# Two-layer decoder step: gated feed-forward, convolution, linear recurrence, memory attention, norms

A Trainium2 kernel in raw Bass, and a series of changes to it. Each change is traced through the code, then its result is given.

The kernel runs two layers, each with a gated feed-forward stage, a mixing stage of convolution, recurrence and memory attention, and a second feed-forward stage, and each stage ends in a layer norm. SP streams numbered weight blocks into the two slots of `raw`; ScalarE rounds each half-block (each quarter of block 0) into `whi`, VectorE writes the remainder into `wlo`, and TensorE forms each of their products as three matmuls into `ps`. For a norm, TensorE sums tiles of `y` and `sq` against `ones` (filled with 1/D) into banks 4 and 5, ScalarE copies the mean out, and VectorE centres and scales `y`, except that TensorE centres the last two pairs in the final norm. GpSimd prepares constants, loads parameters, states and caches, and stores the memory keys and values. The engines are ordered only by counting semaphores, chiefly `raw_full`, `hi_ready`, `lo_ready`, `pe_half` and `drained` for the weight stream.

## The inputs

The reference program's inputs, by name, type and shape:

~~~text
x_prompt: float32 [1, 256, 1024]
x_sample: float32 [8, 4, 1024]
cache_mem_k: float32 [2, 8, 256, 4, 128]
cache_mem_v: float32 [2, 8, 256, 4, 128]
state_conv: float32 [2, 8, 2, 512]
state_lru_conv: float32 [2, 8, 3, 512]
state_lru_h: float32 [2, 8, 512]
mem_prompt: float32 [1, 256, 1024]
ln1_g: float32 [2, 1024]
ln1_b: float32 [2, 1024]
ln2_g: float32 [2, 1024]
ln2_b: float32 [2, 1024]
ln3_g: float32 [2, 1024]
ln3_b: float32 [2, 1024]
ffn1_wg: float32 [2, 1024, 2816]
ffn1_wu: float32 [2, 1024, 2816]
ffn1_wd: float32 [2, 2816, 1024]
ffn2_wg: float32 [2, 1024, 2816]
ffn2_wu: float32 [2, 1024, 2816]
ffn2_wd: float32 [2, 2816, 1024]
w_in: float32 [2, 1024, 6144]
conv_w: float32 [2, 3, 512]
conv_out: float32 [2, 512, 1024]
lru_conv_w: float32 [2, 4, 512]
lru_conv_b: float32 [2, 512]
lru_wa: float32 [2, 8, 64, 64]
lru_ba: float32 [2, 512]
lru_wx: float32 [2, 8, 64, 64]
lru_bx: float32 [2, 512]
lru_lambda: float32 [2, 512]
lru_out: float32 [2, 512, 1024]
w_k_mem: float32 [2, 1024, 512]
w_v_mem: float32 [2, 1024, 512]
att_out: float32 [2, 512, 1024]
w_o: float32 [2, 1024, 1024]
~~~

## The kernel

This version passes the check below. Parts that the changes do not touch are left out, as marked.

~~~python
from contextlib import ExitStack
import concourse.bass as bass
from concourse import mybir
F32 = mybir.dt.float32
F32R = mybir.dt.float32r
ALU = mybir.AluOpType
ACT = mybir.ActivationFunctionType
AX_X = mybir.AxisListType.X
P = 128
HEAD = 128
BC = 256
GELU_C = 0.7978845608028654
GELU_A = 0.044715
ATANH_TERMS = 9
PITCH, SHIFT = 352, 24
WARM_NARROW, WARM_WIDE = 8, 8
ENDS_ON_ACT = 5
PAIRS_ON_DVE = 2
TANH_TABLES = "exp_and_others"
LN_TABLES = "natural_log_exp_and_others"
ROW_NAMES = ("ln1_g", "ln1_b", "ln2_g", "ln2_b", "ln3_g", "ln3_b", "conv_w", "lru_conv_w", "lru_conv_b",
             "lru_ba", "lru_bx", "lru_lambda")
FILLS = (((("k", 0, 0), ("k", 0, 1), ("v", 0, 0), ("v", 0, 1)), (("k", 1, 0),), (("k", 1, 1),)),
         ((("v", 1, 0), ("v", 1, 1)), (), ()))
def halves(K):
    cut = 4 if K > 4 else 2
    return ((0, cut), (cut, K))
class Plan:
# ... lines 29 to 49 left out
    def fills_done(self, l, kind):
        return self.done[l, kind]
    def old_half(self, n, h):
        cut = halves(self.size[n - 2])[0][1]
        return int(halves(self.size[n])[h][1] > cut)
class Order:
    def __init__(self, eng, sem):
        self.eng, self.sem, self.k = eng, sem, 0
    def did(self, ins):
        ins.then_inc(self.sem, 1)
        self.k += 1
        return self.k
    def need(self, k):
        self.eng.wait_ge(self.sem, k)
    def last(self):
        self.need(self.k)
def hybrid_decoder_step(nc, I, O, dims):
    L, NS, TS, TP, M, D, FF, CK, LK, AH = dims
    T = TP + NS * TS
    DC = LW = D // 2
    KD = D // P
    KB = DC // P
    KF = FF // P
    NT = TP // P
    MT = M // P
    assert LW == DC == AH * HEAD and TP == M == BC and KF % 2 == 0 and KD == 8 and KB == 4 and L == len(FILLS)
    ALPHA = (2.0 * L) ** 0.25
    EPS = 1e-5
    SCALE = HEAD ** -0.5
    CG, LG_ = CK - 1 + TS, LK - 1 + TS
    CX, LX = CK - 1 + TP + NS * CG, LK - 1 + TP + NS * LG_
    CO, LO = CX - (CK - 1), LX - (LK - 1)
    CS, LS = TP + CK - 1, TP + LK - 1
    DK = (8, 8, KF - 16)
    PAIRS_F, PAIRS_D = KF // 2, KD // 2
    plan = Plan(L, KF, KB)
    NB = len(plan.size)
# ... lines 87 to 90 left out
    NPR = r
    NSC, NSL = NS * (CK - 1), NS * (LK - 1)
    NST = NSC + NSL + NS
    C_PC, C_PL, C_PH = 0, CK - 1, CK - 1 + LK - 1
    C_SC = C_PH + 1
    C_SL = C_SC + NSC
    C_SH = C_SL + NSL
    NCOL = C_SH + NS
    with ExitStack() as ctx:
        def sb(name, shape, dt=F32):
            return ctx.enter_context(nc.sbuf_tensor(name, shape, dt))
        def sem(name):
            return ctx.enter_context(nc.semaphore(name))
# ... lines 104 to 112 left out
        hh = sb("hh", [P, KF, T], F32R)
        hl = sb("hl", [P, KF, T], F32R)
        kt = sb("kt", [P, AH, M])
        vt = sb("vt", [P, MT, AH * HEAD])
        ident = sb("ident", [P, P])
        ones = sb("ones", [P, P])
        minus = sb("minus", [P, P])
        bd = sb("bd", [P, 2, KB, P])
        pts = sb("pts", [P, L, NPR])
        sts = sb("sts", [P, L, KB, NST])
        der = sb("der", [P, 8, KB])
        eps = sb("eps", [P, 3])
        junk = sb("junk", [P, 2])
# ... lines 126 to 128 left out
        KV, BATCH = AH * M, NS // 2
        kv_more = sb("kv_more", [P, 2, KV])
        POOL_WORDS = 2 * KB * LX + 2 * KB * T + KB * T * 2 + KB * CX + 2 * KB * LX
        pool = sb("pool", [P, POOL_WORDS])
        def view(at, *dims):
            n = 1
            for d in dims:
                n *= d
            v = pool[:, at:at + n]
            assert at + n <= POOL_WORDS
            if len(dims) == 2:
                v = v.rearrange("p (a b) -> p a b", a=dims[0])
            elif len(dims) == 3:
                v = v.rearrange("p (a b c) -> p a b c", a=dims[0], b=dims[1])
            return v
# ... lines 144 to 169 left out
        GROUP = NS * TS
        SPREAD = NS * AH * GROUP
# ... lines 172 to 185 left out
        lnv = view(a, T); a += T
        rstd = view(a, T); a += T
        mem = view(a, KD, M); a += KD * M
        raw_first = view(a, 2, T + 2); a += 2 * (T + 2)
        memh, meml = hh[:, 0:KD, 0:M], hl[:, 0:KD, 0:M]
        ps = ctx.enter_context(nc.psum_tensor("ps", [P, 8, 512], F32))
        raw_full = [[sem(f"raw_full{s}{h}") for h in range(2)] for s in range(2)]
        first_in = [sem("first_in0"), sem("first_in1"), sem("first_in2")]
        second_in = sem("second_in")
        first_hi, first_lo = sem("first_hi"), sem("first_lo")
        warm_ready = sem("warm_ready")
        hi_ready, lo_ready, pe_half, drained = sem("hi_ready"), sem("lo_ready"), sem("pe_half"), sem("drained")
        x_in = [sem("x_in0"), sem("x_in1"), sem("x_in2"), sem("x_in3")]
# ... lines 199 to 203 left out
        der_exp, der_abs = sem("der_exp"), sem("der_abs")
        ffn_tanh, ffn_hi, h_ready = sem("ffn_tanh"), sem("ffn_hi"), sem("h_ready")
        summed, sq_ready, stats_psum = sem("summed"), sem("sq_ready"), sem("stats_psum")
        mean_ready, msq_ready, var_ready, rstd_ready = sem("mean_ready"), sem("msq_ready"), sem("var_ready"), sem("rstd_ready")
        centred, normed, y_last = sem("centred"), sem("normed"), sem("y_last")
        fill_out = sem("fill_out")
        minus_ready, centred_psum = sem("minus_ready"), sem("centred_psum")
        gy_hi, gy_ready, scaled_first, first_ready = (
            sem("gy_hi"), sem("gy_ready"), sem("scaled_first"), sem("first_ready"))
        tile_done, y_tail = sem("tile_done"), sem("y_tail")
        dve_order = sem("dve_order")
        a_full, a_hi, conv_done = sem("a_full"), sem("a_hi"), sem("conv_done")
        xc_ready, bd_psum, bd_tanh = sem("xc_ready"), sem("bd_psum"), sem("bd_tanh")
# ... lines 217 to 222 left out
        qz_zero, qz_ready, s_negmax, s_exp, s_prob, spt_psum, pz_zero, pz_ready, sov_ready, so_psum = (
            sem("qz_zero"), sem("qz_ready"), sem("s_negmax"), sem("s_exp"), sem("s_prob"), sem("spt_psum"),
            sem("pz_zero"), sem("pz_ready"), sem("sov_ready"), sem("so_psum"))
        sc_psum, p_negmax, p_exp, p_prob, prt_psum, prt_ready = (
            sem("sc_psum"), sem("p_negmax"), sem("p_exp"), sem("p_prob"), sem("prt_psum"), sem("prt_ready"))
        pv_psum, c_hi, c_ready = sem("pv_psum"), sem("c_hi"), sem("c_ready")
        def centre_bank(k):
            return k - 4 if k < 6 else k
        block = ctx.enter_context(nc.Block())
        def samples(v, start, width, lo, hi):
            return v[:, :, start:start + NS * width].rearrange("p k (b w) -> p k b w", w=width)[:, :, :, lo:hi]
        def own_columns(v):
            step = AH * GROUP + TS
            return bass.AP(v.tensor, v.offset, [v.ap[0], [step, NS], [GROUP, AH], [1, TS]])
        def tokens(v):
            return v[:, :, TP:T].rearrange("p k (b w) -> p k b w", w=TS)
        def fill_source(f):
            kind, l, c = f
            return I["w_k_mem" if kind == "k" else "w_v_mem"][l, c]
        def gap(q):
            return plan.fills[q]
        def gains(l, ln):
            r = ROWS[f"ln{ln + 1}_g"]
            return pts[:, l, r:r + 2 * KD].rearrange("p (c k) -> p k c", c=2)
        splits = [q for q in range(3 * L) if gap(q)]
        def third(n, q):
            return n + (4 if gap(q) else 3)
        def z_number(l, j):
            fills = len(gap(3 * l))
            return plan.at[l]["Z"] - fills + j + min(j, fills)
        def z_blocks(l):
            fills = gap(3 * l)
            for j in range(12):
                yield z_number(l, j), j, None
                if j < len(fills):
                    yield fills[j][0], None, fills[j][1]
        @block.sync
        def _(sp):
            def load_half(n, s, h, src, old):
                k0, k1 = halves(src.shape[1])[h]
                sp.wait_ge(lo_ready, 2 * (n - 2) + 1 + old)
                sp.dma_start(raw[:, s, k0:k1, :], src[:, k0:k1, :]).then_inc(raw_full[s][h], 16)
            def load(n, s, src):
                for h in range(2):
                    load_half(n, s, h, src, max(h, plan.old_half(n, h)))
            def fills(gap):
                for n, f in gap:
                    load(n, n % 2, fill_source(f))
            for l in range(L):
                at = plan.at[l]
                def ffn(k, f0, d0, gap):
                    if l == 0 and k == 1:
                        src = I["ffn1_wg"][0, 0]
                        for c, full in enumerate((*first_in, raw_full[0][1])):
                            sp.dma_start(raw[:, 0, 2 * c:2 * c + 2, :], src[:, 2 * c:2 * c + 2, :]).then_inc(full, 16)
                        src = I["ffn1_wu"][0, 0]
                        for (k0, k1), full in zip(halves(KD), (second_in, raw_full[1][1])):
                            sp.dma_start(raw[:, 1, k0:k1, :], src[:, k0:k1, :]).then_inc(full, 16)
                    else:
                        n = f0 - len(gap)
                        load(n, n % 2, I[f"ffn{k}_wg"][l, 0])
                        fills(gap)
                        load(f0 + 1, (f0 + 1) % 2, I[f"ffn{k}_wu"][l, 0])
                    with sp.Fori(1, PAIRS_F) as i:
                        for s, w in enumerate((f"ffn{k}_wg", f"ffn{k}_wu")):
                            src = I[w][l, bass.ds(i, 1)].rearrange("o p k n -> p (o k) n")
                            for h in range(2):
                                load_half(f0 + 2 * i + s, (f0 + s) % 2, h, src, h)
                    for b in range(3 * PAIRS_D):
                        j, c = divmod(b, 3)
                        load(d0 + b, (d0 + b) % 2, I[f"ffn{k}_wd"][l, j][:, 8 * c:8 * c + DK[c], :])
                ffn(1, at["F1"], at["D1"], gap(3 * l - 1) if l else ())
                for n, j, f in z_blocks(l):
                    load(n, n % 2, I["w_in"][l, j] if f is None else fill_source(f))
                for b, w in enumerate(("conv_out", "lru_out", "att_out")):
                    for i in range(PAIRS_D):
                        n = at["B"] + 8 * b + 2 * i
                        load(n, n % 2, I["w_in"][l, 12 + 4 * b + i])
                        load(n + 1, (n + 1) % 2, I[w][l, i])
                for j in range(PAIRS_D):
                    load(at["O"] + j, (at["O"] + j) % 2, I["w_o"][l, j])
                ffn(2, at["F2"], at["D2"], gap(3 * l + 1))
            for p in range(PAIRS_D):
                sp.wait_ge(x_full, KD * (3 * L - 1) + min(2 * p + 2, ENDS_ON_ACT))
                if 2 * p + 2 > ENDS_ON_ACT:
                    sp.wait_ge(y_last, 2 * p + 2 - ENDS_ON_ACT)
                sp.dma_start(O["y"][:, 2 * p:2 * p + 2, :], x[:, 2 * p:2 * p + 2, :]).then_inc(y_out, 16)
            sp.wait_ge(k_out, 16 * L)
            sp.wait_ge(v_out, 16 * L)
            sp.wait_ge(col_out, 16 * L)
            sp.wait_ge(y_out, 16 * PAIRS_D)
        @block.gpsimd
        def _(pool_e):
            g = nc.gpsimd
            g.memset(ident[:, :], 0.0).then_inc(consts, 1)
            pool_e.wait_ge(consts, 1)
            g.affine_select(out=ident[:, :], in_=ident[:, :], compare_op=ALU.not_equal, fill=1.0, base=0,
                            pattern=[[-1, P]], channel_multiplier=1).then_inc(consts, 1)
            g.memset(ones[:, :], 1.0 / D).then_inc(consts, 1)
            for i, c in enumerate((4.0, 2.0, 4.0)):
                g.memset(eps[:, i:i + 1], EPS * c * c).then_inc(consts, 1)
            g.memset(junk[:, :], 1.0).then_inc(consts, 1)
            g.memset(bd[:, :, :, :], 0.0).then_inc(bd_zero, 1)
            pool_e.wait_ge(bd_zero, 1)
            pool_e.wait_ge(x_ready, KD)
            g.dma_start(pts[:, :, :], I["params"]).then_inc(pts_in, 16)
            pool_e.wait_ge(h_ready, 3)
            g.dma_start(sts[:, :, :, :], I["states"]).then_inc(sts_in, 16)
            g.dma_start(mem[:, :, :], I["mem"]).then_inc(mem_in, 16)
            for l in range(L):
                if l > 0:
                    pool_e.wait_ge(bd_psum, l * 8)
                for j, w in enumerate(("lru_wa", "lru_wx")):
                    for e in range(2):
                        h = P // 2
                        g.dma_start(bd[e * h:(e + 1) * h, j, :, e * h:(e + 1) * h],
                                    I[w][l].rearrange("(k e) a b -> e a k b", e=2)[e]).then_inc(bd_in, 16)
                pool_e.wait_ge(fill_out, plan.fills_done(l, "k"))
                g.dma_start(O["p_mem_k"][l], kt[:, :, :]).then_inc(k_out, 16)
                pool_e.wait_ge(fill_out, plan.fills_done(l, "v"))
                g.dma_start(O["p_mem_v"][l], vt[:, :, :]).then_inc(v_out, 16)
                for b in range(2 * NS):
                    if b == 2:
                        pool_e.wait_ge(conv_done, l + 1)
                    if b >= BATCH:
                        pool_e.wait_ge(kv_used, l * (2 * NS) + b - BATCH + 1)
                    cache = I["cache_k" if b < NS else "cache_v"][l, b % NS]
                    g.dma_start(kv[b % BATCH], cache).then_inc(kv_in[b % BATCH], 16)
                    if b == BATCH - 1:
                        g.memset(qz_flat, 0.0).then_inc(qz_zero, 1)
                    if b == NS + BATCH - 1:
                        pool_e.wait_ge(p_prob, l * AH + 1)
                        for t in pz_flat:
                            g.memset(t, 0.0).then_inc(pz_zero, 1)
                if l + 1 < L:
                    pool_e.wait_ge(kv_used, (l + 1) * (2 * NS))
                    g.dma_start(mem[:, :, :], I["mem"]).then_inc(mem_in, 16)
                pool_e.wait_ge(col_ready, l + 1)
                g.dma_start(O["cols"][l], cols[:, l]).then_inc(col_out, 16)
            g.memset(minus[:, :], 0.0).then_inc(minus_ready, 1)
            pool_e.wait_ge(minus_ready, 1)
            g.affine_select(out=minus[:, :], in_=minus[:, :], compare_op=ALU.not_equal, fill=-1.0, base=0,
                            pattern=[[-1, P]], channel_multiplier=1).then_inc(minus_ready, 1)
        @block.tensor
        def _(pe):
            mm = nc.tensor.matmul
            pe.wait_ge(consts, 7)
            pe.wait_ge(warm_ready, 1)
            for cols in (8,) * WARM_NARROW + (BC,) * WARM_WIDE:
                mm(ps[:, 7, 0:cols], hh[:, KF - 1, 0:P], hh[:, KF - 1, 0:cols], start=True, stop=True)
            def products(out, wh, wl, mh, ml, start, stop):
                mm(out, wh, mh, start=start, stop=False)
                mm(out, wh, ml, start=False, stop=False)
                return mm(out, wl, mh, start=False, stop=stop)
            def stream(n, s, K, operand, bank, start=True, stop=True, ready=None):
                for h, (k0, k1) in enumerate(halves(K)):
                    pe.wait_ge(lo_ready, 2 * n + h + 1)
                    for k in range(k0, k1):
                        if ready is not None:
# ... lines 382 to 388 left out
            def first_blocks(n):
                for s, k in ((s, k) for s in range(2) for k in range(KD)):
# ... lines 391 to 394 left out
                    if s == 0 and k % 2 == 0:
                        pe.wait_ge(lo_ready if k % 4 else first_lo, k // 4 + 1)
                    for h, (k0, _) in enumerate(halves(KD)):
                        if s == 1 and k == k0:
                            pe.wait_ge(lo_ready, 2 * (n + s) + h + 1)
                    for t in range(2):
                        out = ps[:, 2 * s + t, 0:T]
# ... lines 402 to 411 left out
            def early_block(n, q, blocks, behind_first):
                s = n % 2
                pe.wait_ge(drained, n - blocks)
                for h, (k0, k1) in enumerate(halves(KD)):
                    pe.wait_ge(lo_ready, 2 * n + h + 1)
                    for k in range(k0, k1):
                        pe.wait_ge(gy_ready, (KD + 1) * q + k + 2)
                        for t in range(2):
                            c = slice(t * P, (t + 1) * P)
                            last = products(ps[:, t, 0:T + 2], whi[:, s, k, c], wlo[:, s, k, c],
                                            xh_wide[:, k, 0:T + 2], xl_wide[:, k, 0:T + 2], k == 0, k == KD - 1)
                        if k == 0:
                            behind_first()
                    last.then_inc(pe_half, 1)
            def first_of_x(n, q):
                stream(n, n % 2, KD, x_tiles, 2, ready=lambda k: pe.wait_ge(x_ready, KD * (q + 1) + k + 1))
            def x_tiles(k):
                return xh[:, k, :], xl[:, k, :]
            def h_tiles(first):
                return lambda k: (hh[:, first + k, :], hl[:, first + k, :])
            def fill(n, f):
                s, bank = n % 2, 6
                pe.wait_ge(fill_out, plan.index[n])
                for h, (k0, k1) in enumerate(halves(KD)):
                    pe.wait_ge(lo_ready, 2 * n + h + 1)
                    for k in range(k0, k1):
                        for t in range(2):
                            out, c = ps[:, bank + t, 0:BC], slice(t * P, (t + 1) * P)
                            if f[0] == "k":
                                last = products(out, whi[:, s, k, c], wlo[:, s, k, c], memh[:, k, :], meml[:, k, :],
                                                k == 0, k == KD - 1)
                            else:
                                last = products(out, memh[:, k, c], meml[:, k, c], whi[:, s, k, :], wlo[:, s, k, :],
                                                k == 0, k == KD - 1)
                    last.then_inc(pe_half, 1)
            def centre(k, n):
                if k < KD - 2:
                    pe.wait_ge(drained, n - 2)
                elif k == KD - 2:
                    pe.wait_ge(y_tail, 3 * L)
                else:
                    pe.wait_ge(drained, n + 1)
                mm(ps[:, centre_bank(k), 0:T], ident[:, :], y[:, k, :], start=True, stop=False)
            def last_block(n, K, operand, bank, start, l, ln, blocks):
                q, s, fills = 3 * l + ln, n % 2, gap(3 * l + ln)
                def stat(kind, tile, first=False, last=False):
                    return mm(ps[:, 4 + kind, 0:T], ones[:, :], tile, start=first, stop=last)
                cut = halves(K)[0][1]
                for t in range(2):
                    for k in range(K):
                        if t == 0 and k in (0, cut):
                            pe.wait_ge(lo_ready, 2 * n + (k > 0) + 1)
                        if t == 1 and k == K - 1:
                            for kind in range(2):
                                pe.wait_ge(summed, 8 * q + 7 + kind)
                                stat(kind, sums[:, kind, 0, :], first=True)
                        mh, ml = operand(k)
                        c = slice(t * P, (t + 1) * P)
                        i = products(ps[:, bank + t, 0:T], whi[:, s, k, c], wlo[:, s, k, c], mh, ml,
                                     start and k == 0, k == K - 1)
                        if t == 1 and k in (cut - 1, K - 1):
                            i.then_inc(pe_half, 1)
                    if t == 0:
                        i.then_inc(tile_done, 1)
                def stats():
                    pe.wait_ge(drained, n + 1)
                    stat(0, y[:, KD - 1, :], last=True).then_inc(stats_psum, 1)
                    pe.wait_ge(sq_ready, 5 * q + 5)
                    stat(1, sq[:, 1, :], last=True).then_inc(stats_psum, 1)
                if q == 3 * L - 1:
                    pe.wait_ge(minus_ready, 2)
                    centre(2 * PAIRS_ON_DVE, n)
                    stats()
                    for k in range(2 * PAIRS_ON_DVE, KD, 2):
                        if k > 2 * PAIRS_ON_DVE:
                            centre(k, n)
                        centre(k + 1, n)
                        pe.wait_ge(mean_ready, q + 1)
                        for e in range(2):
                            mm(ps[:, centre_bank(k + e), 0:T], minus[:, :], mean[:, :],
                               start=False, stop=True).then_inc(centred_psum, 1)
                    return
                early_block(n + 1, q, blocks, stats)
                if fills:
                    pe.wait_ge(mem_lo, 2 * (splits.index(q) + 1))
                    fill(*fills[0])
            for l in range(L):
                at = plan.at[l]
                def ffn(f, f0, d0, ln):
                    def pair(i):
                        for s in range(2):
                            n = f0 + 2 * i + s
                            pe.wait_ge(drained, n - 1)
                            stream(n, (f0 + s) % 2, KD, x_tiles, 2 * s)
                    if l + f == 0:
                        first_blocks(f0)
                    else:
                        first_of_x(f0 + 1, 3 * l + 2 * f - 1)
                    with pe.Fori(0, PAIRS_F // 2) as i:
                        pair(2 * i + 1)
                        pair(2 * i + 2)
                    for b in range(3 * PAIRS_D):
                        j, c = divmod(b, 3)
                        n = d0 + b
                        if c == 0:
                            pe.wait_ge(drained, d0 + (-1, 0, 3, 6)[j])
                        pe.wait_ge(h_ready, l * (2 * PAIRS_F) + f * PAIRS_F + (8 * c + DK[c]) // 2)
                        if b < 3 * PAIRS_D - 1:
                            stream(n, n % 2, DK[c], h_tiles(8 * c), 2 * (j % 2), start=c == 0, stop=c == 2)
                        else:
                            last_block(n, DK[c], h_tiles(8 * c), 2 * (j % 2), False, l, ln, 3)
                ffn(0, at["F1"], at["D1"], 0)
                def lru_gates(r):
                    pe.wait_ge(xc_ready, l * KB + 2 * r + 2)
                    pe.wait_ge(bd_in, (l + 1) * 64)
                    pe.wait_ge(fill_out, plan.fills_done(0, "v") if l == 0 else plan.fills_done(1, "v"))
                    if r:
                        pe.wait_ge(bd_tanh, l * 8 + 4)
                    for k in range(2):
                        for j in range(2):
                            mm(ps[:, 4 + 2 * k + j, 0:LO], bd[:, j, 2 * r + k, :], xc[:, 2 * r + k, 0:LO],
                               start=True, stop=True).then_inc(bd_psum, 1)
                Z, B = at["Z"], at["B"]
                for n, j, f in tuple(z_blocks(l))[1 + bool(gap(3 * l)):]:
# ... lines 536 to 544 left out
                def cached(b):
                    pe.wait_ge(kv_in[b % BATCH], 16 * (l * (2 * NS // BATCH) + b // BATCH + 1))
# ... lines 547 to 623 left out
                def sample_outputs(k):
                    if k == KD // 2:
                        pe.wait_ge(sov_ready, l + 1)
                        nc.tensor.transpose(ps[:, 6, HEAD:HEAD + P], sov[:, :], ident[:, :]).then_inc(so_psum, 1)
                for i in range(PAIRS_D):
                    gate(2, i, sample_outputs if i == 0 else None)
# ... lines 630 to 646 left out
        def _(act):
            s_ = nc.scalar
            def split(n, s, k0, k1):
                s_.copy(whi[:, s, k0:k1, :], raw[:, s, k0:k1, :]).then_inc(hi_ready, 1)
            def hi(n, h):
                k0, k1 = halves(plan.size[n])[h]
                act.wait_ge(raw_full[n % 2][h], 16 * (n // 2 + h))
                act.wait_ge(pe_half, 2 * (n - 2) + 1 + plan.old_half(n, h))
                split(n, n % 2, k0, k1)
            for c in range(PAIRS_D):
                s_.dma_start(x[:, 2 * c:2 * c + 2, :], I["x"][:, 2 * c:2 * c + 2, :]).then_inc(x_in[c], 16)
            for c in range(PAIRS_D):
                p = slice(2 * c, 2 * c + 2)
                act.wait_ge((*first_in, raw_full[0][1])[c], 16)
                s_.copy(whi[:, 0, p, :], raw[:, 0, p, :]).then_inc(hi_ready if c % 2 else first_hi, 1)
                act.wait_ge(x_in[c], 16)
                s_.copy(xh[:, p, :], x[:, p, :]).then_inc(xh_ready, 2)
            for (k0, k1), full in zip(halves(KD), (second_in, raw_full[1][1])):
                act.wait_ge(full, 16)
                split(1, 1, k0, k1)
            def load_ln():
                s_.preload_act_table_set(LN_TABLES)
            act.wait_ge(consts, 7)
            for l in range(L):
                at = plan.at[l]
                def ffn(f, f0, d0, ln):
                    q, s = 3 * l + ln, f0 % 2
                    def pair(i, first_of_stage):
                        n = f0 + 2 * i
                        def hi_next(e, h):
                            k0, k1 = halves(KD)[h]
                            act.wait_ge(raw_full[(s + e) % 2][h], 16 * ((f0 + 2 + e) // 2 + h) + 16 * i)
                            act.wait_ge(pe_half, 2 * (n + e) + 1 + h)
                            split(n + 2 + e, (s + e) % 2, k0, k1)
                        def gate_tanh_():
                            s_.activation(th[:, :, :], ps[:, 0:2, 0:T], ACT.Tanh, scale=0.5).then_inc(ffn_tanh, 1)
                        if first_of_stage:
                            act.wait_ge(first_ready, 2 * (q - ln + (0 if f == 0 else 2)))
                            s_.activation(th[:, :, :], sg[:, :, :], ACT.Tanh, scale=0.5).then_inc(ffn_tanh, 1)
                            hi_next(1, 0)
                            hi_next(1, 1)
                            write_x(*divmod(3 * l + 2 * f - 1, 3), 0)
                        else:
                            hi_next(0, 0)
                            act.wait_ge(pe_half, 2 * n + 2)
                            gate_tanh_()
                            hi_next(0, 1)
                            hi_next(1, 0)
                            hi_next(1, 1)
                        act.wait_ge(drained, n + 2)
                        s_.copy(hh[:, bass.ds(i * 2, 2), :], hf[:, :, :]).then_inc(ffn_hi, 1)
                        if first_of_stage:
                            write_x(*divmod(3 * l + 2 * f - 1, 3), 1)
                    start = 0
                    if l + f > 0:
                        pair(0, True)
                        start = 1
                    with act.Fori(start, PAIRS_F) as i:
                        pair(i, False)
                    load_ln()
                    for b in range(3 * PAIRS_D - 1):
                        j, c = divmod(b, 3)
                        n = d0 + b
                        if b == 3 * PAIRS_D - 2 and q in splits:
                            memory_hi(q, 2 * (n - 1) + 2)
                        for h in range(2):
                            if n + 2 < NB:
                                hi(n + 2, h)
                        if c == 2:
                            squares(n, j, l, ln)
                    norm(n + 1, l, ln)
# ... lines 718 to 733 left out
                def gained(l, ln, k):
                    g = ROWS[f"ln{ln + 1}_g"] + k
                    s_.activation(xh[:, k, :], y[:, k, :], ACT.Copy, scale=pts[:, l, g:g + 1]).then_inc(gy_hi, 1)
                def norm(n, l, ln):
                    q, fills = 3 * l + ln, len(gap(3 * l + ln))
                    more = q < 3 * L - 1
                    act.wait_ge(y_tail, q + 1)
                    s_.activation(sq[:, 0, :], y[:, KD - 2, :], ACT.Square).then_inc(sq_ready, 1)
                    if more:
# ... lines 743 to 749 left out
                    s_.activation(msq[:, :], ps[:, 4, 0:T], ACT.Square).then_inc(msq_ready, 1)
                    s_.copy(mean[:, :], ps[:, 4, 0:T]).then_inc(mean_ready, 1)
                    if more:
                        hi(n + 2, 1)
# ... lines 754 to 758 left out
                    def shifted(out, k):
                        return s_.activation(out[:, k, :], y[:, k, :], ACT.Identity, bias=pts[:, l, bc + k:bc + k + 1])
                    if not more:
                        gc = ROWS[f"ln{ln + 1}_g"]
                        for k in range(ENDS_ON_ACT):
                            act.wait_ge(normed, KD * q + k // 2 + 1)
                            s_.activation(x[:, k, :], y[:, k, :], ACT.Identity, bias=pts[:, l, bc + k:bc + k + 1],
                                          scale=pts[:, l, gc + k:gc + k + 1]).then_inc(x_full, 1)
                        return
                    for k in range(KD):
                        act.wait_ge(normed, KD * q + k + 1)
                        if k in (0, KD // 2):
                            act.wait_ge(pe_half, 2 * (n + 1) + 1 + k // (KD // 2))
                        shifted(xh, k).then_inc(xh_ready, 1)
                        if k == KD // 2 - 1:
                            act.wait_ge(pe_half, 2 * (n + 1) + 2)
                            s_.copy(raw_first[:, :, :], ps[:, 0:2, 0:T + 2]).then_inc(drained, 2 if fills else 1)
                        if fills and k in (1, 4):
                            hi(n + 3, k // 4)
                        if k == KD - 2:
                            hi(third(n, q), 0)
                    hi(third(n, q), 1)
                    if ln > 0:
                        s_.preload_act_table_set(TANH_TABLES)
                    for fill in gap(q)[0:1]:
                        evict(*fill)
                    act.wait_ge(scaled_first, q + 1)
                    act.wait_ge(drained, n + 2)
                    first = cv[:, 0:2, :] if ln == 0 else sg
                    for t in range(2):
# ... lines 789 to 795 left out
                def evict(n, f):
                    kind, of, c = f
                    if of > 0:
                        act.wait_ge(k_out if kind == "k" else v_out, 16 * of)
                    act.wait_ge(pe_half, 2 * n + 2)
                    dst = kt[:, 2 * c:2 * c + 2, :] if kind == "k" else vt[:, :, c * BC:(c + 1) * BC]
                    s_.copy(dst, ps[:, 6:8, 0:BC]).then_inc(fill_out, 1)
# ... lines 803 to 808 left out
                Z, B = at["Z"], at["B"]
                blocks = tuple(z_blocks(l))
                def z_hi(n):
                    for h in range(2):
                        hi(n + 2, h)
# ... lines 814 to 908 left out
        def _(dve):
            v = nc.vector
            sub, add, mult = ALU.subtract, ALU.add, ALU.mult
            od = Order(dve, dve_order)
            def rest(out, full, high):
                return v.tensor_tensor(out, full, high.bitcast(F32), sub)
            def split(n, s, h, k0, k1):
                dve.wait_ge(hi_ready, 2 * n + h + 1)
                rest(wlo[:, s, k0:k1, :], raw[:, s, k0:k1, :], whi[:, s, k0:k1, :]).then_inc(lo_ready, 1)
            def lo(n, h):
                k0, k1 = halves(plan.size[n])[h]
                split(n, n % 2, h, k0, k1)
            dve.wait_ge(bd_zero, 1)
            v.tensor_copy(hh[:, KF - 1, 0:BC], bd[:, 0, 0:2, :].rearrange("p k c -> p (k c)")).then_inc(warm_ready, 1)
            for c in range(PAIRS_D):
                p = slice(2 * c, 2 * c + 2)
                dve.wait_ge(hi_ready if c % 2 else first_hi, c // 2 + 1)
                rest(wlo[:, 0, p, :], raw[:, 0, p, :], whi[:, 0, p, :]).then_inc(lo_ready if c % 2 else first_lo, 1)
                dve.wait_ge(x_in[c], 16)
                dve.wait_ge(xh_ready, 2 * c + 2)
# ... lines 929 to 931 left out
            for l in range(L):
                at = plan.at[l]
                def gate_constants():
# ... lines 935 to 958 left out
                    od.did(v.scalar_tensor_tensor(der[:, 2, :], acc, 4.0, der[:, 3, :], mult, add))
                def ffn(f, f0, d0, ln):
                    q, s = 3 * l + ln, f0 % 2
                    done = l * (2 * PAIRS_F) + f * PAIRS_F
                    def pair(i, first_of_stage):
                        n = f0 + 2 * i
                        def lo_next(e, h):
                            split(n + 2 + e, (s + e) % 2, h, *halves(KD)[h])
                        if first_of_stage:
                            lo_next(0, 1)
                            dve.wait_ge(ffn_tanh, done + i + 1)
                            od.did(v.scalar_tensor_tensor(sg[:, :, :], th[:, :, :], 1.0, sg[:, :, :], add, mult))
                            od.last()
                        else:
                            lo_next(0, 0)
                            dve.wait_ge(ffn_tanh, done + i + 1)
                            v.scalar_tensor_tensor(sg[:, :, :], th[:, :, :], 1.0, ps[:, 0:2, 0:T],
                                                   add, mult).then_inc(drained, 1)
                            lo_next(0, 1)
                        lo_next(1, 0)
                        dve.wait_ge(pe_half, 2 * n + 4)
                        dve.wait_ge(drained, n + 1)
                        v.tensor_tensor(hf[:, :, :], sg[:, :, :], ps[:, 2:4, 0:T], mult).then_inc(drained, 1)
                        lo_next(1, 1)
                        dve.wait_ge(ffn_hi, done + i + 1)
                        rest(hl[:, bass.ds(i * 2, 2), :], hf[:, :, :], hh[:, bass.ds(i * 2, 2), :]).then_inc(h_ready, 1)
                    start = 0
                    if l + f > 0:
                        pair(0, True)
                        start = 1
                    with dve.Fori(start, PAIRS_F) as i:
                        pair(i, False)
                    if q > 0:
                        dve.wait_ge(x_full, KD * q)
                    for b in range(3 * PAIRS_D - 1):
                        j, c = divmod(b, 3)
                        n = d0 + b
                        if b == 3 * PAIRS_D - 2 and q in splits:
                            memory_lo(q)
                        if c == 2:
                            residual(n, j, 4 * ALPHA, 3)
                        if n + 2 < NB:
                            lo(n + 2, 0)
                        if c == 2:
                            sum_pair(n, j, q)
                            gained_pair(j, l, ln)
                        if n + 2 < NB:
                            lo(n + 2, 1)
                        if f == 0 and b == 1:
                            gate_constants()
                    norm(n + 1, 4 * ALPHA, 3, l, ln)
# ... lines 1010 to 1014 left out
                def residual(n, j, scale, blocks):
                    dve.wait_ge(pe_half, 2 * n + 2)
                    bank = 2 * (j % 2)
                    v.scalar_tensor_tensor(y[:, 2 * j:2 * j + 2, :], x[:, 2 * j:2 * j + 2, :], scale,
                                           ps[:, bank:bank + 2, 0:T], mult, add).then_inc(drained, blocks)
                def sum_pair(n, j, q):
                    done, squared = 8 * q, 5 * q
# ... lines 1022 to 1049 left out
                def norm(n, scale, blocks, l, ln):
# ... lines 1051 to 1053 left out
                    v.scalar_tensor_tensor(y[:, KD - 2, :], x[:, KD - 2, :], scale, ps[:, bank, 0:T],
                                           mult, add).then_inc(y_tail, 1)
                    for kind, tile in enumerate((y[:, KD - 2, :], sq[:, 0, :])):
                        if kind == 0:
                            dve.wait_ge(y_tail, q + 1)
                        else:
                            dve.wait_ge(sq_ready, 5 * q + 4)
# ... lines 1061 to 1075 left out
                    dve.wait_ge(stats_psum, 2 * q + 2)
                    dve.wait_ge(msq_ready, q + 1)
                    v.tensor_tensor(var[:, :], ps[:, 5, 0:T], msq[:, :], sub).then_inc(var_ready, 1)
                    dve.wait_ge(var_ready, 2 * q + 1)
                    v.tensor_scalar(var[:, :], var[:, :], 0.0, None, ALU.max).then_inc(var_ready, 1)
                    dve.wait_ge(mean_ready, q + 1)
                    for p in range(PAIRS_D if more else PAIRS_ON_DVE):
                        v.tensor_tensor(y[:, 2 * p:2 * p + 2, :], y[:, 2 * p:2 * p + 2, :],
                                        mean[:, :].unsqueeze(1).to_broadcast([P, 2, T]), sub).then_inc(centred, 1)
                    gc, bc = ROWS[f"ln{ln + 1}_g"], ROWS[f"ln{ln + 1}_b"]
                    def scaled(k):
                        dve.wait_ge(centred, PAIRS_D * q + k // 2 + 1)
                        v.scalar_tensor_tensor(y[:, k, :], y[:, k, :], pts[:, l, gc + k:gc + k + 1], rstd[:, :],
                                               mult, mult).then_inc(normed, 1)
# ... lines 1090 to 1103 left out
                                        mult).then_inc(scaled_first, 1)
                    if fills:
                        lo(n + 2, 1)
                    dve.wait_ge(rstd_ready, 2 * q + 2)
                    if not more:
                        for p in range(PAIRS_D):
                            if p < PAIRS_ON_DVE:
                                dve.wait_ge(centred, PAIRS_D * q + p + 1)
                                from_mean = y[:, 2 * p:2 * p + 2, :]
                            else:
                                dve.wait_ge(centred_psum, 2 * (p - PAIRS_ON_DVE) + 2)
                                bank = centre_bank(2 * p)
                                from_mean = ps[:, bank:bank + 2, 0:T]
                            v.tensor_tensor(y[:, 2 * p:2 * p + 2, :], from_mean,
                                            rstd[:, :].unsqueeze(1).to_broadcast([P, 2, T]), mult).then_inc(normed, 1)
                        for k in range(ENDS_ON_ACT, KD):
                            dve.wait_ge(normed, KD * q + k // 2 + 1)
                            v.tensor_scalar(x[:, k, :], y[:, k, :], pts[:, l, gc + k:gc + k + 1],
                                            pts[:, l, bc + k:bc + k + 1], mult, add).then_inc(y_last, 1)
                        return
                    scaled(0)
# ... lines 1125 to 1136 left out
                Z, B, O_ = at["Z"], at["B"], at["O"]
# ... lines 1138 to 1233 left out
                def gate_lo(b, i, h):
                    lo(B + 8 * b + 2 * i + 2, h)
# ... lines 1236 to 1356 left out
def kernel(**inputs):
# ... lines 1358 to 1362 left out
    L, D, FF = a["ffn1_wg"].shape
    _, TP, _ = a["x_prompt"].shape
    NS, TS, _ = a["x_sample"].shape
    M = a["mem_prompt"].shape[1]
    CK, DC = a["conv_w"].shape[1:]
    LK = a["lru_conv_w"].shape[1]
    AH, HD = a["cache_mem_k"].shape[3:]
    KD, KB, T = D // P, DC // P, TP + NS * TS
    def cut(w, first, cols):
        w = w[:, :, first:first + cols]
        return w.reshape(L, w.shape[1] // P, P, cols // BC, BC).transpose(0, 3, 2, 1, 4)
# ... lines 1374 to 1389 left out
    NSC, NSL = NS * (CK - 1), NS * (LK - 1)
# ... lines 1391 to 1394 left out
    for name, value in arrays.items():
        value = _np.ascontiguousarray(value)
        feeds[f"in_{name}"] = value
        I[name] = nc.dram_tensor(f"in_{name}", value.shape, _mybir.dt.from_np(value.dtype), kind="ExternalInput").ap()
    for name, shape in outs.items():
        O[name] = nc.dram_tensor(f"out_{name}", shape, _mybir.dt.float32, kind="ExternalOutput").ap()
# ... lines 1401 to 1413 left out
~~~

## The check

Each version is built for the chip and then run in the instruction-level simulator with its race detector on. The run must end, and the outputs must be finite and agree with the reference within bounds. A version can fail by a data race (a PSUM bank conflict among them), a semaphore race, a deadlock, NaN or inf, wrong values, a read of memory that it has not written, or a refusal by the build. The simulator fills memory that was never written with NaN and refuses most reads of bytes that still belong to an earlier tile.

## Change 1, to the kernel above

~~~diff
--- before.py
+++ after.py
@@ -15,9 +15,6 @@
 PITCH, SHIFT = 352, 24
 WARM_NARROW, WARM_WIDE = 8, 8
 ENDS_ON_ACT = 5
-PAIRS_ON_DVE = 2
-TANH_TABLES = "exp_and_others"
-LN_TABLES = "natural_log_exp_and_others"
 ROW_NAMES = ("ln1_g", "ln1_b", "ln2_g", "ln2_b", "ln3_g", "ln3_b", "conv_w", "lru_conv_w", "lru_conv_b",
              "lru_ba", "lru_bx", "lru_lambda")
 FILLS = (((("k", 0, 0), ("k", 0, 1), ("v", 0, 0), ("v", 0, 1)), (("k", 1, 0),), (("k", 1, 1),)),
@@ -116,7 +113,6 @@
         vt = sb("vt", [P, MT, AH * HEAD])
         ident = sb("ident", [P, P])
         ones = sb("ones", [P, P])
-        minus = sb("minus", [P, P])
         bd = sb("bd", [P, 2, KB, P])
         pts = sb("pts", [P, L, NPR])
         sts = sb("sts", [P, L, KB, NST])
@@ -302,7 +298,7 @@
                 for j in range(PAIRS_D):
                     load(at["O"] + j, (at["O"] + j) % 2, I["w_o"][l, j])
                 ffn(2, at["F2"], at["D2"], gap(3 * l + 1))
-            for p in range(PAIRS_D):
+            for p in range(PAIRS_D - 1):
                 sp.wait_ge(x_full, KD * (3 * L - 1) + min(2 * p + 2, ENDS_ON_ACT))
                 if 2 * p + 2 > ENDS_ON_ACT:
                     sp.wait_ge(y_last, 2 * p + 2 - ENDS_ON_ACT)
@@ -359,10 +355,6 @@
                     g.dma_start(mem[:, :, :], I["mem"]).then_inc(mem_in, 16)
                 pool_e.wait_ge(col_ready, l + 1)
                 g.dma_start(O["cols"][l], cols[:, l]).then_inc(col_out, 16)
-            g.memset(minus[:, :], 0.0).then_inc(minus_ready, 1)
-            pool_e.wait_ge(minus_ready, 1)
-            g.affine_select(out=minus[:, :], in_=minus[:, :], compare_op=ALU.not_equal, fill=-1.0, base=0,
-                            pattern=[[-1, P]], channel_multiplier=1).then_inc(minus_ready, 1)
         @block.tensor
         def _(pe):
             mm = nc.tensor.matmul
@@ -444,14 +436,6 @@
                                 last = products(out, memh[:, k, c], meml[:, k, c], whi[:, s, k, :], wlo[:, s, k, :],
                                                 k == 0, k == KD - 1)
                     last.then_inc(pe_half, 1)
-            def centre(k, n):
-                if k < KD - 2:
-                    pe.wait_ge(drained, n - 2)
-                elif k == KD - 2:
-                    pe.wait_ge(y_tail, 3 * L)
-                else:
-                    pe.wait_ge(drained, n + 1)
-                mm(ps[:, centre_bank(k), 0:T], ident[:, :], y[:, k, :], start=True, stop=False)
             def last_block(n, K, operand, bank, start, l, ln, blocks):
                 q, s, fills = 3 * l + ln, n % 2, gap(3 * l + ln)
                 def stat(kind, tile, first=False, last=False):
@@ -479,17 +463,7 @@
                     pe.wait_ge(sq_ready, 5 * q + 5)
                     stat(1, sq[:, 1, :], last=True).then_inc(stats_psum, 1)
                 if q == 3 * L - 1:
-                    pe.wait_ge(minus_ready, 2)
-                    centre(2 * PAIRS_ON_DVE, n)
                     stats()
-                    for k in range(2 * PAIRS_ON_DVE, KD, 2):
-                        if k > 2 * PAIRS_ON_DVE:
-                            centre(k, n)
-                        centre(k + 1, n)
-                        pe.wait_ge(mean_ready, q + 1)
-                        for e in range(2):
-                            mm(ps[:, centre_bank(k + e), 0:T], minus[:, :], mean[:, :],
-                               start=False, stop=True).then_inc(centred_psum, 1)
                     return
                 early_block(n + 1, q, blocks, stats)
                 if fills:
@@ -665,7 +639,7 @@
                 act.wait_ge(full, 16)
                 split(1, 1, k0, k1)
             def load_ln():
-                s_.preload_act_table_set(LN_TABLES)
+                s_.activation(junk[:, 1:2], junk[:, 0:1], ACT.Ln)
             act.wait_ge(consts, 7)
             for l in range(L):
                 at = plan.at[l]
@@ -764,6 +738,8 @@
                             act.wait_ge(normed, KD * q + k // 2 + 1)
                             s_.activation(x[:, k, :], y[:, k, :], ACT.Identity, bias=pts[:, l, bc + k:bc + k + 1],
                                           scale=pts[:, l, gc + k:gc + k + 1]).then_inc(x_full, 1)
+                        act.wait_ge(y_last, KD - ENDS_ON_ACT)
+                        s_.dma_start(O["y"][:, KD - 2:KD, :], x[:, KD - 2:KD, :]).then_inc(y_out, 16)
                         return
                     for k in range(KD):
                         act.wait_ge(normed, KD * q + k + 1)
@@ -778,8 +754,6 @@
                         if k == KD - 2:
                             hi(third(n, q), 0)
                     hi(third(n, q), 1)
-                    if ln > 0:
-                        s_.preload_act_table_set(TANH_TABLES)
                     for fill in gap(q)[0:1]:
                         evict(*fill)
                     act.wait_ge(scaled_first, q + 1)
@@ -1079,7 +1053,7 @@
                     dve.wait_ge(var_ready, 2 * q + 1)
                     v.tensor_scalar(var[:, :], var[:, :], 0.0, None, ALU.max).then_inc(var_ready, 1)
                     dve.wait_ge(mean_ready, q + 1)
-                    for p in range(PAIRS_D if more else PAIRS_ON_DVE):
+                    for p in range(PAIRS_D):
                         v.tensor_tensor(y[:, 2 * p:2 * p + 2, :], y[:, 2 * p:2 * p + 2, :],
                                         mean[:, :].unsqueeze(1).to_broadcast([P, 2, T]), sub).then_inc(centred, 1)
                     gc, bc = ROWS[f"ln{ln + 1}_g"], ROWS[f"ln{ln + 1}_b"]
@@ -1107,14 +1081,8 @@
                     dve.wait_ge(rstd_ready, 2 * q + 2)
                     if not more:
                         for p in range(PAIRS_D):
-                            if p < PAIRS_ON_DVE:
-                                dve.wait_ge(centred, PAIRS_D * q + p + 1)
-                                from_mean = y[:, 2 * p:2 * p + 2, :]
-                            else:
-                                dve.wait_ge(centred_psum, 2 * (p - PAIRS_ON_DVE) + 2)
-                                bank = centre_bank(2 * p)
-                                from_mean = ps[:, bank:bank + 2, 0:T]
-                            v.tensor_tensor(y[:, 2 * p:2 * p + 2, :], from_mean,
+                            dve.wait_ge(centred, PAIRS_D * q + p + 1)
+                            v.tensor_tensor(y[:, 2 * p:2 * p + 2, :], y[:, 2 * p:2 * p + 2, :],
                                             rstd[:, :].unsqueeze(1).to_broadcast([P, 2, T]), mult).then_inc(normed, 1)
                         for k in range(ENDS_ON_ACT, KD):
                             dve.wait_ge(normed, KD * q + k // 2 + 1)
~~~

The change moves centring of the last two pairs in the final norm from TensorE to an in-place subtraction on VectorE, stores the last pair of `x` from ScalarE's queue, replaces the `LN_TABLES` preload with an `ACT.Ln` on `junk`, and drops the `TANH_TABLES` preload. Two things are to be checked: whether `y_last` covers every write to `x[:, KD - 2:KD, :]` before that store, and whether `centred` orders each in-place update of `y`.

The last pair of `x` is tiles 6 and 7. In the final norm ScalarE writes tiles 0 to 4, and VectorE writes tiles 5, 6 and 7 under `for k in range(ENDS_ON_ACT, KD)`, each adding 1 to `y_last`. ScalarE waits for `KD - ENDS_ON_ACT` = 3, the full count, so both tiles are written before its store. SP now covers p = 0, 1, 2, tiles 0 to 5. The stores are disjoint, and 3 + 1 of them make the 64 in `sp.wait_ge(y_out, 16 * PAIRS_D)`.

With q = 5, TensorE's remaining read of `y` sits in `stats()`, and VectorE waits for `stats_psum` at 12 and `mean_ready` at 6 before subtracting. Five earlier norms gave `centred` 20, and this one adds 4. Pair p is scaled after 20 + p + 1 and after `rstd_ready`, so each pair is centred before it is scaled.

`load_ln` reads `junk`, whose memset of 1.0 is the seventh `consts` increment. `act.wait_ge(consts, 7)` stands before the layer loop.

Verdict: it passes the check.

Result: the version passed the check.

## Change 2, on top of change 1

~~~diff
--- before.py
+++ after.py
@@ -185,7 +185,7 @@
         raw_first = view(a, 2, T + 2); a += 2 * (T + 2)
         memh, meml = hh[:, 0:KD, 0:M], hl[:, 0:KD, 0:M]
         ps = ctx.enter_context(nc.psum_tensor("ps", [P, 8, 512], F32))
-        raw_full = [[sem(f"raw_full{s}{h}") for h in range(2)] for s in range(2)]
+        raw_full = [sem("raw_full0"), sem("raw_full1")]
         first_in = [sem("first_in0"), sem("first_in1"), sem("first_in2")]
         second_in = sem("second_in")
         first_hi, first_lo = sem("first_hi"), sem("first_lo")
@@ -203,7 +203,6 @@
         mean_ready, msq_ready, var_ready, rstd_ready = sem("mean_ready"), sem("msq_ready"), sem("var_ready"), sem("rstd_ready")
         centred, normed, y_last = sem("centred"), sem("normed"), sem("y_last")
         fill_out = sem("fill_out")
-        minus_ready, centred_psum = sem("minus_ready"), sem("centred_psum")
         gy_hi, gy_ready, scaled_first, first_ready = (
             sem("gy_hi"), sem("gy_ready"), sem("scaled_first"), sem("first_ready"))
         tile_done, y_tail = sem("tile_done"), sem("y_tail")
@@ -222,8 +221,6 @@
         sc_psum, p_negmax, p_exp, p_prob, prt_psum, prt_ready = (
             sem("sc_psum"), sem("p_negmax"), sem("p_exp"), sem("p_prob"), sem("prt_psum"), sem("prt_ready"))
         pv_psum, c_hi, c_ready = sem("pv_psum"), sem("c_hi"), sem("c_ready")
-        def centre_bank(k):
-            return k - 4 if k < 6 else k
         block = ctx.enter_context(nc.Block())
         def samples(v, start, width, lo, hi):
             return v[:, :, start:start + NS * width].rearrange("p k (b w) -> p k b w", w=width)[:, :, :, lo:hi]
@@ -254,13 +251,9 @@
                     yield fills[j][0], None, fills[j][1]
         @block.sync
         def _(sp):
-            def load_half(n, s, h, src, old):
-                k0, k1 = halves(src.shape[1])[h]
-                sp.wait_ge(lo_ready, 2 * (n - 2) + 1 + old)
-                sp.dma_start(raw[:, s, k0:k1, :], src[:, k0:k1, :]).then_inc(raw_full[s][h], 16)
             def load(n, s, src):
-                for h in range(2):
-                    load_half(n, s, h, src, max(h, plan.old_half(n, h)))
+                sp.wait_ge(lo_ready, 2 * n - 2)
+                sp.dma_start(raw[:, s, 0:src.shape[1], :], src).then_inc(raw_full[s], 16)
             def fills(gap):
                 for n, f in gap:
                     load(n, n % 2, fill_source(f))
@@ -269,10 +262,10 @@
                 def ffn(k, f0, d0, gap):
                     if l == 0 and k == 1:
                         src = I["ffn1_wg"][0, 0]
-                        for c, full in enumerate((*first_in, raw_full[0][1])):
+                        for c, full in enumerate((*first_in, raw_full[0])):
                             sp.dma_start(raw[:, 0, 2 * c:2 * c + 2, :], src[:, 2 * c:2 * c + 2, :]).then_inc(full, 16)
                         src = I["ffn1_wu"][0, 0]
-                        for (k0, k1), full in zip(halves(KD), (second_in, raw_full[1][1])):
+                        for (k0, k1), full in zip(halves(KD), (second_in, raw_full[1])):
                             sp.dma_start(raw[:, 1, k0:k1, :], src[:, k0:k1, :]).then_inc(full, 16)
                     else:
                         n = f0 - len(gap)
@@ -281,9 +274,8 @@
                         load(f0 + 1, (f0 + 1) % 2, I[f"ffn{k}_wu"][l, 0])
                     with sp.Fori(1, PAIRS_F) as i:
                         for s, w in enumerate((f"ffn{k}_wg", f"ffn{k}_wu")):
-                            src = I[w][l, bass.ds(i, 1)].rearrange("o p k n -> p (o k) n")
-                            for h in range(2):
-                                load_half(f0 + 2 * i + s, (f0 + s) % 2, h, src, h)
+                            load(f0 + 2 * i + s, (f0 + s) % 2,
+                                 I[w][l, bass.ds(i, 1)].rearrange("o p k n -> p (o k) n"))
                     for b in range(3 * PAIRS_D):
                         j, c = divmod(b, 3)
                         load(d0 + b, (d0 + b) % 2, I[f"ffn{k}_wd"][l, j][:, 8 * c:8 * c + DK[c], :])
@@ -624,18 +616,19 @@
                 s_.copy(whi[:, s, k0:k1, :], raw[:, s, k0:k1, :]).then_inc(hi_ready, 1)
             def hi(n, h):
                 k0, k1 = halves(plan.size[n])[h]
-                act.wait_ge(raw_full[n % 2][h], 16 * (n // 2 + h))
+                if h == 0:
+                    act.wait_ge(raw_full[n % 2], 16 * (n // 2 + 1))
                 act.wait_ge(pe_half, 2 * (n - 2) + 1 + plan.old_half(n, h))
                 split(n, n % 2, k0, k1)
             for c in range(PAIRS_D):
                 s_.dma_start(x[:, 2 * c:2 * c + 2, :], I["x"][:, 2 * c:2 * c + 2, :]).then_inc(x_in[c], 16)
             for c in range(PAIRS_D):
                 p = slice(2 * c, 2 * c + 2)
-                act.wait_ge((*first_in, raw_full[0][1])[c], 16)
+                act.wait_ge((*first_in, raw_full[0])[c], 16)
                 s_.copy(whi[:, 0, p, :], raw[:, 0, p, :]).then_inc(hi_ready if c % 2 else first_hi, 1)
                 act.wait_ge(x_in[c], 16)
                 s_.copy(xh[:, p, :], x[:, p, :]).then_inc(xh_ready, 2)
-            for (k0, k1), full in zip(halves(KD), (second_in, raw_full[1][1])):
+            for (k0, k1), full in zip(halves(KD), (second_in, raw_full[1])):
                 act.wait_ge(full, 16)
                 split(1, 1, k0, k1)
             def load_ln():
@@ -649,7 +642,8 @@
                         n = f0 + 2 * i
                         def hi_next(e, h):
                             k0, k1 = halves(KD)[h]
-                            act.wait_ge(raw_full[(s + e) % 2][h], 16 * ((f0 + 2 + e) // 2 + h) + 16 * i)
+                            if h == 0:
+                                act.wait_ge(raw_full[(s + e) % 2], 16 * ((f0 + 2 + e) // 2 + 1) + 16 * i)
                             act.wait_ge(pe_half, 2 * (n + e) + 1 + h)
                             split(n + 2 + e, (s + e) % 2, k0, k1)
                         def gate_tanh_():
~~~

The change loads each weight block from block 2 on with one DMA on one `raw_full` semaphore per slot instead of two halves on two, and deletes `minus_ready`, `centred_psum` and `centre_bank`. Two things are to be checked: whether `lo_ready` at `2 * n - 2` means the slot's earlier block is fully read, and whether each `raw_full` count awaited at `h == 0` in `hi` and `hi_next` matches the block they split.

Each block adds 2 to `lo_ready`, one per half, and block 0 adds its two at c = 1 and c = 3. VectorE adds them in block order, so 2 * n - 2 is reached when the second half of block n - 2 has been subtracted. That subtraction reads `raw` and first waits for `hi_ready` at 2 * (n - 2) + 2, so ScalarE's copy out of the slot is finished too. Neither step needs block n, so SP's wait closes no circle.

Block 0 raises `raw_full[0]` by 16 with its fourth quarter, and block 1 raises `raw_full[1]` by 16 with its second half. Every later block adds 16 to its slot, so block m is complete at 16 * (m // 2 + 1), the value in `hi`. In `hi_next`, m = f0 + 2 * i + 2 + e gives the printed `16 * ((f0 + 2 + e) // 2 + 1) + 16 * i`. One DMA carries both halves, and half 0 is split first. SP's next increment of that semaphore follows block m's `lo_ready`, hence ScalarE's wait.

The version it starts from keeps only definitions of the deleted names.

Verdict: it passes the check.

Result: the version passed the check.

## Change 3, on top of change 1

This one passes the check and is taken as given; later changes start from it.

~~~diff
--- before.py
+++ after.py
@@ -15,6 +15,9 @@
 PITCH, SHIFT = 352, 24
 WARM_NARROW, WARM_WIDE = 8, 8
 ENDS_ON_ACT = 5
+PAIRS_ON_DVE = 2
+TANH_TABLES = "exp_and_others"
+LN_TABLES = "natural_log_exp_and_others"
 ROW_NAMES = ("ln1_g", "ln1_b", "ln2_g", "ln2_b", "ln3_g", "ln3_b", "conv_w", "lru_conv_w", "lru_conv_b",
              "lru_ba", "lru_bx", "lru_lambda")
 FILLS = (((("k", 0, 0), ("k", 0, 1), ("v", 0, 0), ("v", 0, 1)), (("k", 1, 0),), (("k", 1, 1),)),
@@ -203,7 +206,6 @@
         mean_ready, msq_ready, var_ready, rstd_ready = sem("mean_ready"), sem("msq_ready"), sem("var_ready"), sem("rstd_ready")
         centred, normed, y_last = sem("centred"), sem("normed"), sem("y_last")
         fill_out = sem("fill_out")
-        minus_ready, centred_psum = sem("minus_ready"), sem("centred_psum")
         gy_hi, gy_ready, scaled_first, first_ready = (
             sem("gy_hi"), sem("gy_ready"), sem("scaled_first"), sem("first_ready"))
         tile_done, y_tail = sem("tile_done"), sem("y_tail")
@@ -222,8 +224,6 @@
         sc_psum, p_negmax, p_exp, p_prob, prt_psum, prt_ready = (
             sem("sc_psum"), sem("p_negmax"), sem("p_exp"), sem("p_prob"), sem("prt_psum"), sem("prt_ready"))
         pv_psum, c_hi, c_ready = sem("pv_psum"), sem("c_hi"), sem("c_ready")
-        def centre_bank(k):
-            return k - 4 if k < 6 else k
         block = ctx.enter_context(nc.Block())
         def samples(v, start, width, lo, hi):
             return v[:, :, start:start + NS * width].rearrange("p k (b w) -> p k b w", w=width)[:, :, :, lo:hi]
~~~

## Change 4, on top of change 3

~~~diff
--- before.py
+++ after.py
@@ -15,9 +15,6 @@
 PITCH, SHIFT = 352, 24
 WARM_NARROW, WARM_WIDE = 8, 8
 ENDS_ON_ACT = 5
-PAIRS_ON_DVE = 2
-TANH_TABLES = "exp_and_others"
-LN_TABLES = "natural_log_exp_and_others"
 ROW_NAMES = ("ln1_g", "ln1_b", "ln2_g", "ln2_b", "ln3_g", "ln3_b", "conv_w", "lru_conv_w", "lru_conv_b",
              "lru_ba", "lru_bx", "lru_lambda")
 FILLS = (((("k", 0, 0), ("k", 0, 1), ("v", 0, 0), ("v", 0, 1)), (("k", 1, 0),), (("k", 1, 1),)),
@@ -260,7 +257,7 @@
                 sp.dma_start(raw[:, s, k0:k1, :], src[:, k0:k1, :]).then_inc(raw_full[s][h], 16)
             def load(n, s, src):
                 for h in range(2):
-                    load_half(n, s, h, src, max(h, plan.old_half(n, h)))
+                    load_half(n, s, h, src, plan.old_half(n, h))
             def fills(gap):
                 for n, f in gap:
                     load(n, n % 2, fill_source(f))
~~~

The change deletes three constants and makes `load` pass `plan.old_half(n, h)` alone to `load_half`, where it took the maximum of that and `h`. Two things are to be checked: whether the `lo_ready` wait covers the last read of the `raw` rows each half overwrites, and whether the earlier DMA on the same `raw_full[s][h]` has been completed and awaited before the next one is issued.

Take n = `at["B"]` + 1, the first `conv_out` block. It has `KB` = 4 tiles, in halves 0:2 and 2:4. It reuses the slot of block n - 2, the last `w_in` block of `z_blocks`, with 8 tiles in halves 0:4 and 4:8. `plan.old_half(n, 1)` tests 4 > 4 and gives 0, so the second half waits for `lo_ready` at 2 * (n - 2) + 1, where `max` with h gave 2 * (n - 2) + 2. At that count VectorE and, before it, ScalarE have read rows 0:4. Rows 2:4 lie inside them, so no row is overwritten early.

Rows 4:8 of block n - 2 arrive on `raw_full[s][1]`, and ScalarE awaits 16 * ((n - 2) // 2 + 1) there in `hi(n - 2, 1)`. The awaited `lo_ready` count comes from half 0, which travels on `raw_full[s][0]`; it says nothing of this wait on `raw_full[s][1]`. SP can therefore issue the next 16 on that semaphore before ScalarE's wait has passed.

The Trainium skill's page "DMA: Bandwidth & Descriptors" says each DMA engine posts its own increment. Increments of both DMAs can together satisfy the wait, and ScalarE then splits rows that have not landed.

Verdict: it fails with a semaphore race.

Result: the version failed with a semaphore race.

~~~text
SemaphoreRace: SP (I-218) increments semaphore 103:raw_full11 from 400 to 416 and is not ordered after Activation (I-9416)'s wait for it >= 400, which can be met by SP (I-210) (incremented it to 400) and also by this update: on hardware the wait may pass after either.
~~~
